# A change to a kernel

A Trainium2 kernel in raw Bass. Each change is traced through the code before it is run; then its result is given, and at the end why.

## The inputs

From the reference program:

~~~python
D_MODEL = 1024
BATCH = 1
SEQ = 256
DEPTH = 2
N_A = DEPTH // 2
N_B = DEPTH - N_A
CONV_WIDTH = 31
FFN_CONV_WIDTH = 3
D_FF = 2816
N_HEADS = 8
HEAD_DIM = D_MODEL // N_HEADS
WINDOWS = (128, 512, 2048)
DILATIONS = (1, 4, 16)
N_GROUPS = len(WINDOWS)
Q_WIDTH = N_GROUPS * N_HEADS * HEAD_DIM
BLOCK = 128
EPS = 1e-6
NEG_INF = -1e30
DEPTH_2 = 1
GRID_W = 64
CTX_LEN = 256
NH_M = 4
DQK_M = D_MODEL // 8
DV_M = D_MODEL // 4
MLSTM_CHUNK = 128
NH_D = 8
DH_D = D_MODEL // 16
Q_BLOCK = 128
ROPE_BASE = 10000.0
N_EXPERTS = 32
TOP_K = 4
D_FF_2 = D_MODEL
SWIGLU_LIMIT = 7.0
SWIGLU_ALPHA = 1.702
EXPERT_BLOCK = 128
NORM_EPS = 1e-6
SPLIT_SIZES = (NH_M * DQK_M, NH_M * DQK_M, NH_M * DV_M, 4 * NH_M, NH_M * DV_M,
               NH_D * 2 * DH_D, NH_D * 2 * DH_D, NH_D * 2 * DH_D, D_MODEL, D_MODEL)
IN_COLS = sum(SPLIT_SIZES)
_drawn_inputs = setup_inputs
def setup_inputs(seed=0):
    out = dict(first_inputs(seed))
    for name, value in second_inputs(seed + 1).items():
        if name != "x":
            out[name + "_2"] = value
    return out
def setup_inputs(seed=0):
    import zlib
    import numpy as np
    out = dict(_drawn_inputs(seed))
    spreads = {}
    factors = {'ffn_post_g': 3.363,
     'cm_b_in': 4.267,
     'cm_ln_b': 4.022,
     'kv_norm_g': 3.891,
     'ffn_dw_b': 4.194,
     'ctx_2': 2.962,
     'ada_b_2': 4.351,
     'norm1_g_2': 8.0,
     'norm2_g_2': 8.0,
     'mlstm_gate_b_2': 2.883,
     'mlstm_norm_g_2': 121.211,
     'diff_lambda_2': 8.0,
     'diff_norm_g_2': 40.819,
     'router_b_2': 36.247,
     'exp_b1_2': 38.282,
     'exp_b2_2': 200.0,
     'final_norm_g_2': 26.968}
    for name, (base, spread) in spreads.items():
        noise = np.random.default_rng([zlib.crc32(name.encode()), seed]).standard_normal(out[name].shape)
        drawn = base * np.exp(spread * noise) if base else spread * noise
        out[name] = jnp.asarray(drawn.astype(out[name].dtype))
    for name, factor in factors.items():
        out[name] = (out[name] * factor).astype(out[name].dtype)
    return out
~~~

## The kernel

This version passes the check below. Parts that the changes do not touch are left out, as marked.

~~~python
from contextlib import ExitStack
import numpy as np
import concourse.bass as bass
from concourse import mybir
P = 128
T = 256
D = 1024
KT = D // P
D_FF = 2816
FT = D_FF // P
TAPS = 31
GROUPS = 3
HEADS = 8
EXPERTS = 32
TOP_K = 4
CAP = 64
# ... lines 17 to 23 stand in the diff
UNIT_BANKS = 3
STAT = 3
WORK = 4
EPS = 1e-6
# ... lines 28 to 36 left out
AX = mybir.AxisListType
# ... lines 38 to 47 left out
FIRST_UNIT, SLABS_OF, UNITS_OF = {}, {}, {}
LOADS = []
_u = 0
for _n, _k, _w in SCHEDULE:
    FIRST_UNIT[_n], SLABS_OF[_n], UNITS_OF[_n] = _u, _k, _w
# ... lines 53 to 61 left out
SLAB_AT = {_at: _g for _g, _at in enumerate(LOADS)}
DENSE_SLABS, UNITS = len(LOADS), _u
# ... lines 64 to 127 left out
class Steps:
    def __init__(self, eng, sem):
        self.eng, self.sem, self.n, self.base = eng, sem, 0, 0
    def do(self, ins):
        self.n += 1
        ins.then_inc(self.sem, 1)
        return self.n
    def ended(self, upto=None):
        self.eng.wait_ge(self.sem, self.base + (self.n if upto is None else upto))
    def __call__(self, ins):
        self.do(ins)
        self.ended()
def build(nc, d_x, d_ctx, d_par, d_con, d_mmask, d_rows, d_gatew, d_routerw, d_b1, d_b2, d_cond, d_dense, d_experts, d_out):
    ctx = ExitStack()
    with ctx:
        sems = {}
        norms = ["n0", "ln", "n1", "n2", "n3", "n4", "n6", "n7", "n8", "nc", "n9"]
# ... lines 145 to 151 stand in the diff
            for i, s in enumerate(stages):
                shared[f"{s}_{kind}"] = (f"{kind}_from_{stages[0]}_on", i * count)
        def before(name):
            return shared.get(name, (name, 0))[1]
        def sem(name):
            name = shared.get(name, (name, 0))[0]
            if name not in sems:
                sems[name] = ctx.enter_context(nc.semaphore(name))
            return sems[name]
# ... lines 161 to 163 left out
        spare = sb("spare", 3 * SLAB)
        X = sb("X", KT * T)[:, :].rearrange("p (c t) -> p c t", c=KT)
# ... lines 166 to 169 left out
        arena = sb("arena", arena_n)
        small = sb("small", 512)
        banks = [ctx.enter_context(nc.psum_tensor(f"bank{i}", [P, 512], F32)) for i in range(8)]
        def C(name, n=128, at=0):
            return con[:, CON[name] + at:CON[name] + at + n]
        def par_col(name, i):
            return par[:, PAR[name] + i:PAR[name] + i + 1]
        def area(at, n):
            assert at + n <= arena_n, (at, n)
            return arena[:, at:at + n]
        def tiles(ap, c):
            return ap.rearrange("p (c t) -> p c t", c=c)
        ident, ones = C("ident"), C("ones")
        H = tiles(area(0, 2048), KT)
        SQ = tiles(area(2048, 2048), KT)
        RS = area(4096, 512)
        TMP = area(4608, 1024)
        NB = 5632
        PADW = TAPS - 1 + T
        G = tiles(area(NB, KT * PADW), KT)
# ... lines 190 to 207 left out
        UC = tiles(area(NB, 2048), KT)
# ... lines 209 to 227 left out
        DPT = tiles(area(NB, 1024), 4)
        GO, GA, SQM = (tiles(spare[:, SLAB * i:SLAB * (i + 1)], KT) for i in range(3))
        GB = tiles(area(NB + 6144, 2048), KT)
        YM = tiles(area(NB + 11264, 2048), KT)
# ... lines 232 to 258 stand in the diff
        EPS_COL = small[:, 120:121]
        EPS_D = small[:, 96:97]
        ONE_COL = small[:, 122:123]
        GS1 = tiles(small[:, 128:144], 8)
        GS2 = small[:, 144:152]
        LAM = small[:, 152:160]
# ... lines 265 to 279 stand in the diff
            eng.wait_ge(sem(f"unit{u % UNIT_BANKS}"), u // UNIT_BANKS + 1)
        def unit_half(eng, u, halves):
            eng.wait_ge(sem(f"read{u % UNIT_BANKS}"), 2 * (u // UNIT_BANKS) + halves)
        def read_sem(u):
# ... lines 284 to 287 left out
        def units_read(eng, name):
            last = FIRST_UNIT[name] + UNITS_OF[name]
            for u in range(last - UNIT_BANKS, last):
                unit_half(eng, u, 2)
# ... lines 292 to 295 left out
        def slab_used(eng, g):
            name, i = LOADS[g]
            if name == "ada":
                eng.wait_ge(sem("ada_done"), ada_products(i + 1))
            elif name == "gb":
                eng.wait_ge(sem("gb_done"), 2 * i + 2)
            elif UNITS_OF[name]:
                unit_ready(eng, FIRST_UNIT[name] + ((i + 1) * UNITS_OF[name] - 1) // SLABS_OF[name])
            else:
                eng.wait_ge(sem(name + "_slab"), before(name + "_slab") + i + 1)
        def extra_passes(eng):
# ... lines 307 to 319 stand in the diff
        for i in range(2):
            second.append((FIRST_UNIT["mq"] + i, [MQ[:, 2 * i + j, :] for j in range(2)]))
        for name, to in (("mk", MK), ("mv", MV), ("dq", DQ), ("dk", DK), ("dv", DV)):
# ... lines 323 to 336 left out
        def acc(c):
            return banks[WORK + c // 2][:, (c % 2) * T:(c % 2 + 1) * T]
        block = ctx.enter_context(nc.Block())
        @block.sync
        def _(sp):
            sp.dma_start(X, d_x).then_inc(sem("x_in"), 16)
# ... lines 343 to 348 stand in the diff
                    sp.dma_start(rows[:, :], d_rows).then_inc(sem("rows_in"), 16)
                    sp.dma_start(GW, d_gatew).then_inc(sem("gatew_in"), 16)
                if g == RING - 1:
                    sp.dma_start(CSR, tiles(d_cond, 2)).then_inc(sem("cond_in"), 16)
                if g == SLAB_AT["mq", 1]:
                    sp.wait_ge(sem("ffn1_out_slab"), before("ffn1_out_slab") + 11)
                    sp.dma_start(CT, d_ctx).then_inc(sem("ctx_in"), 16)
# ... lines 356 to 365 stand in the diff
            def expert_used(n, j):
                if j < 16:
# ... lines 368 to 396 stand in the diff
                w = slab(g).rearrange("p (k n) -> p k n", k=KT)
                slab_loaded(pe, g)
                if u >= UNIT_BANKS:
# ... lines 400 to 458 left out
            def attention():
                def scores(h):
                    if h:
                        pe.wait_ge(sem("att_masked"), 4 * h)
                    for qt, keys, ats in ((1, 256, (0, 256, 512)), (0, 128, (768, 896, 1024))):
                        for g in range(GROUPS):
                            at = ats[g]
# ... lines 466 to 585 left out
            for h in range(4):
# ... lines 587 to 609 left out
                for v in range(2):
                    for kt in range(4):
                        at = h * T + v * P
# ... lines 613 to 653 left out
                    pe.wait_ge(sem("d_out"), h)
# ... lines 655 to 658 left out
            def do_stat(first, end):
                for h in range(first, end):
                    pe.wait_ge(sem("do_sq"), before("do_sq") + h + 1)
# ... lines 662 to 665 left out
            pe.wait_ge(sem("d_out"), HEADS)
            stage("wa", HM, "a_out", count=1)
            do_stat(6, 8)
            stage("wa", HM, first=1, count=3)
# ... lines 670 to 709 stand in the diff
                    for c in range(4 * b, 4 * b + 4):
                        for t in range(2):
                            ins = nc.tensor.matmul(banks[4 + b][:, (c % 4) * P:(c % 4 + 1) * P], U2T[:, t, c * P:(c + 1) * P],
                                                   SEL[:, t, :], start=(t == 0), stop=(t == 1))
                    ins.then_inc(sem("gathered"), 1)
            def scatter(n):
                pe.wait_ge(sem("ye"), n * 2 + 1)
                pe.wait_ge(sem("sgt"), n + 1)
                for j in range(4):
                    pe.wait_ge(sem("scat_read"), n * 4 + (j + 1))
                    for c in (2 * j, 2 * j + 1):
# ... lines 721 to 742 stand in the diff
            def hidden(n):
                for c in range(4):
                    pe.wait_ge(sem("act"), n * 4 + (c + 3))
                    for j in range(2):
                        ins = nc.tensor.transpose(banks[6 + c // 2][:, (c % 2 * 2 + j) * P:(c % 2 * 2 + j + 1) * P],
# ... lines 748 to 789 stand in the diff
            scatter(n_end)
            pe.wait_ge(sem("scat_read"), n_end * 4 + 6)
            stat("n11", 0, mean)
        @block.scalar
        def _(act):
            def square(name, src, ready=None, sq=SQ):
                for c in range(KT):
                    if ready:
                        act.wait_ge(sem(ready), before(ready) + c + 1)
                    nc.scalar.activation(sq[:, c, :], src(c), ACT.Square).then_inc(sem(name + "_sq"), 1)
            def root(name, half):
                if before(name + "_root"):
                    act.wait_ge(sem(name + "_root"), before(name + "_root"))
                nc.scalar.activation(small[:, 121:122], EPS_COL, ACT.Sqrt)
                act.wait_ge(sem(name + "_sum"), before(name + "_sum") + 1)
                nc.scalar.activation(RS[:, half * T:(half + 1) * T], banks[STAT][:, half * T:(half + 1) * T],
                                     ACT.Sqrt, bias=EPS_COL).then_inc(sem(name + "_root"), 1)
            def ffn_in(layer):
                name = f"ffn{layer}_in"
                for j in range(FT + 1):
                    if j < FT:
# ... lines 811 to 814 left out
                        for half, buf in ((0, F_CA), (1, F_CG)):
                            c = half * FT + j
                            nc.scalar.activation(buf[:, j % 2, :], half_of(u, half), ACT.Identity,
                                                 bias=par_col("ffn_dw_b", layer * 44 + c),
# ... lines 819 to 824 left out
            def attention():
                def exps(h):
                    S, Pm, sm = A_S[h % 2], A_P[h % 2], A_SM[h % 2]
                    for i, (a, b) in enumerate(((0, 768), (768, 1152))):
# ... lines 829 to 831 left out
                        nc.scalar.activation(Pm[:, a:b], S[:, a:b], ACT.Exp, bias=sm[:, 2 + i:3 + i],
                                             accum_out=sm[:, 4 + i:5 + i]).then_inc(sem("att_exp"), 1)
# ... lines 834 to 851 left out
            for j in range(8):
                u = FIRST_UNIT["cm_in"] + j
                unit_ready(act, u)
                nc.scalar.activation(G[:, j, TAPS - 1:], half_of(u, 0), ACT.Identity,
                                     bias=par_col("cm_b_in", j)).then_inc(read_sem(u), 1)
                nc.scalar.activation(SG[:, j, :], half_of(u, 1), ACT.Sigmoid,
                                     bias=par_col("cm_b_in", 8 + j)).then_inc(read_sem(u), 1)
# ... lines 859 to 870 left out
            for j in range(8):
                u = FIRST_UNIT["cm_out"] + j // 2
                unit_ready(act, u)
                nc.scalar.activation(SQ[:, j, :], half_of(u, j % 2), ACT.Square,
                                     bias=par_col("cm_b_out", j)).then_inc(sem("n1_sq"), 1)
# ... lines 876 to 968 left out
            for h in range(HEADS):
# ... lines 970 to 978 left out
                nc.scalar.copy(DO[:, h, :], banks[2][:, 0:T]).then_inc(sem("d_out"), 1)
                act.wait_ge(sem("d_out"), h + 1)
                nc.scalar.activation(SQD[:, h, :], DO[:, h, :], ACT.Square).then_inc(sem("do_sq"), 1)
# ... lines 982 to 987 left out
            for b in range(4):
                act.wait_ge(sem("do_sum"), 1 if b < 3 else 2)
                nc.scalar.activation(RSD[:, 512 * b:512 * b + 512], banks[4 + b][:, :], ACT.Sqrt, bias=EPS_D,
                                     scale=(1.0 - LAM_INIT) ** -2).then_inc(sem("do_root"), 1)
            gate("ga", GA)
            gate("gb", GB)
            for c in range(KT):
                unit_half(act, FIRST_UNIT["wo"] + c // 2, c % 2 + 1)
# ... lines 996 to 1006 stand in the diff
                for b in range(2):
                    act.wait_ge(sem("gathered"), n * 2 + (b + 1))
                    nc.scalar.copy(XGT[:, 4 * b:4 * b + 4, :], tiles(banks[4 + b][:, :], 4)).then_inc(sem("xgt"), 1)
            def sigmoid(n, c):
# ... lines 1011 to 1017 stand in the diff
                act.wait_ge(sem("scattered"), n * 4 + 4)
                nc.scalar.copy(SGT, banks[4][:, 0:256]).then_inc(sem("sgt"), 1)
                sigmoid(n, 2)
                sigmoid(n, 3)
                spread(n + 1)
                act.wait_ge(sem("down"), n * 4 + 4)
                for b in range(2):
                    act.wait_ge(sem("act_t"), n * 2 + (b + 3))
                    nc.scalar.copy(ACTT[:, 4 * b:4 * b + 4, :], tiles(banks[6 + b][:, :], 4)).then_inc(sem("act_out"), 1)
                act.wait_ge(sem("down"), n * 4 + 8)
                for b in range(2):
# ... lines 1029 to 1036 stand in the diff
            V = nc.vector
            def rstd(name, half):
                dve.wait_ge(sem(name + "_root"), before(name + "_root") + 1)
                r = RS[:, half * T:(half + 1) * T]
# ... lines 1041 to 1112 left out
            def ada(first, end):
                for i in range(first, end):
                    slab_loaded(dve, SLAB_AT["ada", i])
                    w = tiles(slab(SLAB_AT["ada", i]), 2)
                    for j in range(2):
                        for v in range(2 if i < ADA_BOTH else 1):
# ... lines 1119 to 1121 left out
                            V.scalar_tensor_tensor(JUNK[:, n % 3, :], w[:, j, :], 1.0, CSR[:, v, :], ALU.mult, ALU.mult,
                                                   accum_out=MOD[:, 2 * i + j, v:v + 1]).then_inc(sem("ada_done"), 1)
# ... lines 1124 to 1319 left out
                V.tensor_tensor(HM[:, c, :], HM[:, c, :], GO[:, c, :], ALU.mult).then_inc(sem("a_out"), 1)
# ... lines 1321 to 1323 left out
                dve.wait_ge(sem("ga_sig"), c // 2 + 1)
                V.tensor_tensor(YM[:, c, :], GA[:, c, :], half_of(u, c % 2), ALU.mult).then_inc(read_sem(u), 1)
            for b in range(4):
                dve.wait_ge(sem("do_root"), b + 1)
# ... lines 1328 to 1332 left out
            for c in range(KT):
                me.ended(me.n - 3 + c // 2)
                V.scalar_tensor_tensor(DO[:, c, :], DO[:, c, :], par_col("d_norm", c), RSD[:, c * T:(c + 1) * T],
                                       ALU.mult, ALU.mult).then_inc(sem("b_out"), 1)
# ... lines 1337 to 1342 stand in the diff
                unit_ready(dve, u)
                if c >= 4:
                    dve.wait_ge(sem("ym"), c - 3)
                dve.wait_ge(sem("gb_sig"), c // 2 + 1)
                V.tensor_tensor(t[:, c % 4, :], GB[:, c, :], half_of(u, c % 2), ALU.mult).then_inc(read_sem(u), 1)
                unit_half(dve, u, c % 2 + 1)
                V.tensor_tensor(YM[:, c, :], YM[:, c, :], t[:, c % 4, :], ALU.add).then_inc(sem("ym"), 1)
            for c in range(KT):
                u = FIRST_UNIT["wo"] + c // 2
                unit_ready(dve, u)
                V.scalar_tensor_tensor(X[:, c, :], half_of(u, c % 2), MOD[:, 16 + c, 0:1], X[:, c, :], ALU.mult, ALU.add)\
                 .then_inc(read_sem(u), 1)
            units_read(dve, "wo")
# ... lines 1356 to 1440 stand in the diff
                moe.do(V.tensor_copy(POSC, POSA[:, :, bass.ds(n * 2, 4)]))
# ... lines 1442 to 1450 stand in the diff
                    dve.wait_ge(sem("act"), n * 4 + (c + 1))
                    dve.wait_ge(sem("up"), n * 8 + (2 * c + 2))
                    V.tensor_scalar(tiles(glu, 2), bank[:, :, 0, :], 7.0, None, ALU.min).then_inc(sem("up_read"), 1)
                    V.tensor_scalar(tiles(lin, 2), bank[:, :, 1, :], 7.0, -7.0, ALU.min, ALU.max)\
                     .then_inc(sem("up_read"), 1)
                    dve.wait_ge(sem("up_read"), n * 8 + (2 * c + 6))
                    moe(V.scalar_tensor_tensor(lin, lin, 1.0, glu, ALU.add, ALU.mult))
                    dve.wait_ge(sem("sig"), n * 4 + (c + 1))
                    if c == 0:
                        dve.wait_ge(sem("act_t"), n * 2 + 2)
                    V.tensor_tensor(ACTS[:, c, :], lin, sig, ALU.mult).then_inc(sem("act"), 1)
                    if c == 1:
                        add_scattered(n)
                dve.wait_ge(sem("up"), n * 8 + 8)
                one_hot((n + 1) % PAIRS)
                assert moe.n == MOE_STEPS
            passes(dve, body)
# ... lines 1468 to 1476 stand in the diff
    return w.reshape(KT, P, halves, n, 256 // halves).transpose(3, 1, 0, 2, 4).reshape(n, P, SLAB)
def columns(a):
    return np.ascontiguousarray(a).reshape(-1, P).T
# ... lines 1480 to 1528 left out
~~~

## The check

Each version is built for the chip and then run in the instruction-level simulator with its race detector on. The run must end, and the outputs must be finite and agree with the reference within bounds. A version can fail by a data race, a semaphore race, a deadlock, NaN or inf, wrong values, a read of memory that it has not written, or a refusal by the build. The simulator fills memory that was never written with NaN and refuses most reads of bytes that still belong to an earlier tile. The race detector takes semaphore waits and drains, with what follows from them, as order. Queue order serves between TensorE's matmuls and transposes, except in the row-tile case below; on another engine it does not order a compute instruction's write after an earlier compute instruction's read, whatever the distance. It also counts as data races, when nothing orders them, two engines on one PSUM bank and 32-partition quadrant, reads included; two matmuls from different row tiles of one tiling mode into one bank and quadrant; and two Pool instructions in which different Q7 cores both read or both write the same 16 partitions, the cores being counted from each operand's start partition. A wait on an engine's compute instruction covers its earlier compute instructions. Most reads of SBUF or PSUM bytes last written under another tensor's name are refused, padding included.

## Change 1, to the kernel above

~~~diff
--- before.py
+++ after.py
@@ -17,7 +17,7 @@
 PAIRS = EXPERTS // 2
 SLAB = 2048
 RING = 5
-EXPERT_RING = 12
+EXPERT_RING = 16
 ADA_SLABS = 24
 ADA_BOTH = 8
 ADA_EARLY = 12
@@ -145,7 +145,7 @@
         shared = {}
         for kind, count, stages in (
                 ("sq", KT, norms + ["hm", "do", "n10", "n11"]), ("sum", 1, norms + ["n10", "n11"]),
-                ("root", 1, norms + ["n10", "n11"]), ("x", KT, ["n1", "n3", "n6", "n8", "n11"]),
+                ("root", 1, norms + ["n10", "n11"]), ("x", KT, ["n1", "n3", "n6", "n8"]),
                 ("h", KT, ["n0", "n2", "n4", "n5", "n7", "n11"]), ("h", KT, ["ln", "nc", "n9", "n10"]),
                 ("p", KT, ["nc", "n9", "n10"]), ("tap", 2 * FT, ["ffn0", "ffn1"]), ("silu", FT, ["ffn0", "ffn1"]),
                 ("act", FT, ["ffn0", "ffn1"]), ("out_slab", FT // 2, ["ffn0", "ffn1"])):
@@ -232,27 +232,28 @@
         RSM = area(NB + 8192, 1024)
         RSD = area(NB + 14336, 2048)
         SQD = SQM
-        U2T = tiles(area(NB, 2048), 2)
-        YACC = tiles(area(NB + 2048, 2048), KT)
-        XGT = tiles(area(NB + 4096, 1024), KT)
-        GL, LN, SGM = (tiles(area(NB + 5120 + 512 * i, 512), 2) for i in range(3))
-        ACTT = tiles(area(NB + 6656, 1024), 8)
-        YE = area(NB + 7680, 1024)
-        SGT = area(NB + 8704, 256)
-        SEL = tiles(area(NB + 8960, 256), 2)
-        SELG = tiles(area(NB + 9216, 256), 2)
+        XGT = tiles(area(0, 1024), KT)
+        ACTT = tiles(area(1024, 1024), 8)
+        GL, LN, SGM = (tiles(area(2048 + 512 * i, 512), 2) for i in range(3))
+        SEL = tiles(area(3584, 256), 2)
+        SELG = tiles(area(3840, 256), 2)
+        MO = 4608
+        U2T = tiles(area(NB + 6144, 2048), 2)
+        ACTS = tiles(area(NB + 8192, 1024), 4)
+        YE = area(NB + 9216, 1024)
+        SGT = area(NB + 10240, 256)
+        RW = SGT.rearrange("p (k n) -> p k n", k=KT)
         NCOL = 4 * EXPERTS + 2
-        POSA = tiles(area(NB + 9472, 2 * NCOL), 2)
-        GATA = tiles(area(NB + 9472 + 2 * NCOL, 2 * NCOL), 2)
-        MO = NB + 9472 + 4 * NCOL
+        POSA = tiles(area(NB + 10496, 2 * NCOL), 2)
+        GATA = tiles(area(NB + 10496 + 2 * NCOL, 2 * NCOL), 2)
         POSC = tiles(area(MO + 32, 8), 2)
         GATC = tiles(area(MO + 40, 4), 2)
         NEXT = arena[:, MO + 44:MO + 45].bitcast(I32)
         SR = [area(MO + 64 + 64 * i, 64) for i in range(9)]
-        GTT = arena[0:EXPERTS, MO + 640:MO + 896]
-        MORE = [spare[:, SLAB * i:SLAB * (i + 1)] for i in range(3)] + [area(NB + 11264 + SLAB * i, SLAB) for i in range(4)]
-        B2 = arena[0:EXPERTS, NB + 19456:NB + 20480]
-        ACTS = tiles(area(NB + 19456, 1024), 4)
+        LGT = arena[0:EXPERTS, MO + 640:MO + 896]
+        MORE = [area(NB + at, SLAB) for at in (0, 2048, 4096, 17408, 19456, 13312, 15360)]
+        MORE += [spare[:, SLAB * i:SLAB * (i + 1)] for i in range(3)]
+        LAST_SLOT = area(NB + 11264, SLAB)
         B1 = arena[0:EXPERTS, NB + 21504:NB + 23552]
         ONEH = arena[0:EXPERTS, MO + 896:MO + 1024]
         MOD = tiles(small[:, 0:96], 48)
@@ -265,15 +266,18 @@
         LW = small[:, 160:288]
         DMX, DNM, DDEN, DREC = ([small[:, 288 + 8 * i + 4 * b:292 + 8 * i + 4 * b] for b in range(2)] for i in range(4))
         GW = small[:, 320:448].rearrange("p (k n) -> p k n", k=KT)
-        RW = area(NB + 20480, 256).rearrange("p (k n) -> p k n", k=KT)
         def slab(g):
             return ring[:, (g % RING) * SLAB:(g % RING + 1) * SLAB]
         def expert_slab(j):
             q = j % EXPERT_RING
-            return slab(DENSE_SLABS + q) if q < RING else MORE[q - RING]
+            if q < len(MORE):
+                return MORE[q]
+            return slab(DENSE_SLABS + q - len(MORE)) if in_ring(q) else LAST_SLOT
+        def in_ring(q):
+            return len(MORE) <= q < len(MORE) + RING
         def slot_sem(j):
             q = j % EXPERT_RING
-            return sem(f"slab{(DENSE_SLABS + q) % RING if q < RING else q}")
+            return sem(f"slab{(DENSE_SLABS + q - len(MORE)) % RING}" if in_ring(q) else f"slot{q}")
         def slab_loaded(eng, g):
             eng.wait_ge(sem(f"slab{g % RING}"), 16 * (g // RING + 1))
         def unit_ready(eng, u):
@@ -307,13 +311,15 @@
             eng.wait_ge(sem("extra"), 1)
             return eng.value_load(NEXT[0:1, 0:1], min_val=0, max_val=3)
         def passes(eng, body, first=None):
-            with eng.Fori(0 if first is None else first, PAIRS) as p:
-                body(p)
+            with eng.Fori(0 if first is None else first, PAIRS // 2) as m:
+                for odd in range(2):
+                    body(m * 2, odd)
             extra = extra_passes(eng)
             loaded[eng] = extra
             with eng.If(extra > 0):
-                with eng.Fori(PAIRS, (extra + 1) * PAIRS) as n:
-                    body(n)
+                with eng.Fori(PAIRS // 2, (extra + 1) * (PAIRS // 2)) as m:
+                    for odd in range(2):
+                        body(m * 2, odd)
         def total_pairs(eng):
             return (loaded[eng] + 1) * PAIRS
         second = []
@@ -343,6 +349,8 @@
             first = CON["upto"]
             sp.dma_start(con[:, 0:first], d_con[:, 0:first]).then_inc(sem("con_in"), 16)
             sp.dma_start(par[:, :], d_par).then_inc(sem("par_in"), 16)
+            def first_load(j):
+                sp.dma_start(expert_slab(j), d_experts[j]).then_inc(slot_sem(j), 16)
             for g in range(DENSE_SLABS):
                 if g == 2:
                     sp.dma_start(con[:, first:NCON], d_con[:, first:NCON]).then_inc(sem("tables_in"), 16)
@@ -356,10 +364,24 @@
                 if g == SLAB_AT["dk", 0]:
                     sp.wait_ge(sem("n9_sum"), before("n9_sum") + 1)
                     sp.dma_start(MMASK, tiles(d_mmask, 4)).then_inc(sem("mmask_in"), 16)
-                if g == SLAB_AT["wa", 0]:
+                if g == SLAB_AT["wb", 1]:
                     sp.wait_ge(sem("d_pv"), HEADS)
+                    for j in range(5):
+                        first_load(j)
+                if g == SLAB_AT["wo", 0]:
+                    sp.wait_ge(sem("b_out"), KT)
+                    for j in range(5, 7):
+                        first_load(j)
+                    sp.wait_ge(sem("a_out"), KT)
+                    first_load(7)
+                    sp.wait_ge(sem("do_root"), 4)
+                    first_load(8)
+                    units_read(sp, "wa")
+                    first_load(9)
                     sp.dma_start(RW, d_routerw).then_inc(sem("routerw_in"), 16)
-                    sp.dma_start(B2, d_b2).then_inc(sem("b2_in"), 16)
+                if g == SLAB_AT["wo", 2]:
+                    sp.wait_ge(sem("ye"), 1)
+                    sp.dma_start(YE[0:EXPERTS, :], d_b2).then_inc(sem("b2_in"), 16)
                 if g >= RING:
                     slab_used(sp, g - RING)
                 sp.dma_start(slab(g), d_dense[g]).then_inc(sem(f"slab{g % RING}"), 16)
@@ -368,29 +390,31 @@
                     sp.wait_ge(sem("up"), n * 8 + (j // 2 + 1))
                 else:
                     sp.wait_ge(sem("down"), n * 4 + (4 + (j - 16) // 2 + 1))
-            for j in range(24):
-                if j < RING:
-                    slab_used(sp, DENSE_SLABS + j - RING)
-                elif j < EXPERT_RING:
-                    unit_ready(sp, FIRST_UNIT["wo"] + 3)
-                else:
-                    expert_used(0, j - EXPERT_RING)
-                sp.dma_start(expert_slab(j), d_experts[j]).then_inc(slot_sem(j), 16)
-                if j == RING:
-                    sp.dma_start(B1, d_b1).then_inc(sem("b1_in"), 16)
-            def body(n):
-                p = n % PAIRS
-                for j in range(24):
+            unit_ready(sp, FIRST_UNIT["wb"] + 3)
+            sp.dma_start(B1, d_b1).then_inc(sem("b1_in"), 16)
+            for r in range(RING):
+                slab_used(sp, DENSE_SLABS + r - RING)
+                first_load(len(MORE) + r)
+            unit_ready(sp, FIRST_UNIT["wo"] + 3)
+            first_load(EXPERT_RING - 1)
+            for j in range(EXPERT_RING, 48):
+                expert_used((j - EXPERT_RING) // 24, (j - EXPERT_RING) % 24)
+                first_load(j)
+            def body(p, odd):
+                for j in range(24 * odd, 24 * odd + 24):
                     if j < EXPERT_RING:
-                        expert_used(n - 1, j + 24 - EXPERT_RING)
+                        back = j + 48 - EXPERT_RING
+                        expert_used(p - 2 + back // 24, back % 24)
                     else:
-                        expert_used(n, j - EXPERT_RING)
-                    src = d_experts[bass.ds(p * 24 + j, 1)].rearrange("o p n -> (o p) n")
+                        back = j - EXPERT_RING
+                        expert_used(p + back // 24, back % 24)
+                    src = d_experts[bass.ds(p % PAIRS * 24 + j, 1)].rearrange("o p n -> (o p) n")
                     sp.dma_start(expert_slab(j), src).then_inc(slot_sem(j), 16)
             passes(sp, body, 1)
-            sp.wait_ge(sem("n11_h"), before("n11_h") + KT)
-            sp.dma_start(d_out, H).then_inc(sem("out_done"), 16)
-            sp.wait_ge(sem("out_done"), 16)
+            for c in range(0, KT, 2):
+                sp.wait_ge(sem("n11_h"), before("n11_h") + c + 2)
+                sp.dma_start(d_out[:, c:c + 2, :], H[:, c:c + 2, :]).then_inc(sem("out_done"), 16)
+            sp.wait_ge(sem("out_done"), 64)
         @block.tensor
         def _(pe):
             def product(u, g, src, token_major=False, wait_chunk=None):
@@ -670,40 +694,37 @@
             stage("wb", DO, "b_out")
             stage("wo", YM, "ym")
             stat("n10", 1, mean)
-            pe.wait_ge(sem("do_root"), 4)
-            for t in range(2):
-                for c in range(KT):
-                    if t == 0:
-                        pe.wait_ge(sem("n10_h"), before("n10_h") + c + 1)
-                    ins = nc.tensor.transpose(banks[4 + 2 * t + c // 4][:, (c % 4) * P:(c % 4 + 1) * P],
-                                              H[:, c, t * P:(t + 1) * P], ident)
-                    if c % 4 == 3:
-                        ins.then_inc(sem("u2_tr"), 1)
             units_read(pe, "wo")
             pe.wait_ge(sem("routerw_in"), 16)
+            for k in range(KT):
+                pe.wait_ge(sem("n10_h"), before("n10_h") + k + 1)
+                ins = nc.tensor.matmul(banks[0][0:EXPERTS, 0:T], RW[:, k, :], H[:, k, :], start=(k == 0), stop=(k == KT - 1))
+            ins.then_inc(sem("logits_t"), 1)
+            pe.wait_ge(sem("do_root"), 4)
+            def turn_tokens(b):
+                for c in range(4 * (b % 2), 4 * (b % 2) + 4):
+                    ins = nc.tensor.transpose(banks[4 + b][:, (c % 4) * P:(c % 4 + 1) * P],
+                                              H[:, c, b // 2 * P:(b // 2 + 1) * P], ident)
+                ins.then_inc(sem("u2_tr"), 1)
+            turn_tokens(0)
+            pe.wait_ge(sem("lgt"), 1)
             for t in range(2):
-                for k in range(KT):
-                    ins = nc.tensor.matmul(banks[0][:, 32 * t:32 * t + 32], H[:, k, t * P:(t + 1) * P], RW[:, k, :],
-                                           start=(k == 0), stop=(k == KT - 1))
+                ins = nc.tensor.transpose(banks[2][:, 32 * t:32 * t + 32], LGT[:, t * P:(t + 1) * P],
+                                          ident[0:EXPERTS, 0:EXPERTS])
             ins.then_inc(sem("logits"), 1)
-            pe.wait_ge(sem("chosen"), 2)
-            M0, M1 = SR[0][:, 0:32], SR[0][:, 32:64]
-            nc.tensor.matmul(banks[1][:, 0:32], C("before"), M0, start=True, stop=True)
-            nc.tensor.matmul(banks[1][:, 32:64], ones, M0, start=True, stop=False)
-            nc.tensor.matmul(banks[1][:, 32:64], C("before"), M1, start=False, stop=True)
-            nc.tensor.matmul(banks[1][:, 64:96], ones, M0, start=True, stop=False)
-            nc.tensor.matmul(banks[1][:, 64:96], ones, M1, start=False, stop=True).then_inc(sem("places"), 1)
-            pe.wait_ge(sem("gate_w"), 2)
+            for b in range(1, 4):
+                turn_tokens(b)
+            pe.wait_ge(sem("chosen"), 1)
+            M0 = SR[0][:, 0:32]
+            nc.tensor.matmul(banks[1][:, 0:64], C("before"), SR[0], start=True, stop=False, skip_group_check=True)
+            for to in (32, 64):
+                nc.tensor.matmul(banks[1][:, to:to + 32], ones, M0, start=False, stop=to == 32, skip_group_check=True)
+            nc.tensor.matmul(banks[1][:, 64:96], ones, SR[0][:, 32:64], start=False, stop=True, skip_group_check=True)\
+                .then_inc(sem("places"), 1)
+            pe.wait_ge(sem("gate_w"), 1)
             for t in range(2):
                 ins = nc.tensor.transpose(banks[2][0:EXPERTS, t * P:(t + 1) * P], SR[1][:, 32 * t:32 * t + 32], ident)
             ins.then_inc(sem("gate_t"), 1)
-            pe.wait_ge(sem("gtt"), 1)
-            pe.wait_ge(sem("b2_in"), 16)
-            pe.wait_ge(sem("u2_out"), 4)
-            for c in range(KT):
-                ins = nc.tensor.matmul(acc(c), B2[:, c * P:(c + 1) * P], GTT, start=True, stop=True)
-                if c % 2:
-                    ins.then_inc(sem("b2_done"), 1)
             def gather(n):
                 pe.wait_ge(sem("sel"), n + 1)
                 for b in range(2):
@@ -721,22 +742,23 @@
                         ins = nc.tensor.matmul(banks[6 + j % 2][:, (c % 2) * T:(c % 2 + 1) * T], YE[:, c * P:(c + 1) * P],
                                                SGT, start=True, stop=True)
                     ins.then_inc(sem("scattered"), 1)
-            def expert_loaded(n, j):
+            def expert_loaded(p, j):
                 q = j % EXPERT_RING
-                earlier = (DENSE_SLABS + q) // RING if q < RING else 0
-                pe.wait_ge(slot_sem(j), n * (16 * 24 // EXPERT_RING) + 16 * (earlier + j // EXPERT_RING + 1))
-            def up(n, first, end):
+                earlier = (DENSE_SLABS + q - len(MORE)) // RING if in_ring(q) else 0
+                pe.wait_ge(slot_sem(j), p * (16 * 24 // EXPERT_RING) + 16 * (earlier + j // EXPERT_RING + 1))
+            def up(p, odd, first, end):
+                n = p + odd
                 for i in range(first, end):
                     if i % 2 == 0:
                         pe.wait_ge(sem("up_read"), n * 8 + (i + 2))
                     for e in range(2):
                         o = banks[i // 2 % 2][e * CAP:(e + 1) * CAP, i % 2 * T:(i % 2 + 1) * T]
                         nc.tensor.matmul(o, ONEH[:, e * CAP:(e + 1) * CAP], B1[:, i * T:(i + 1) * T], start=True, stop=False)
-                        expert_loaded(n, 2 * i + e)
+                        expert_loaded(p, 24 * odd + 2 * i + e)
                     for k in range(KT):
                         for e in range(2):
                             o = banks[i // 2 % 2][e * CAP:(e + 1) * CAP, i % 2 * T:(i % 2 + 1) * T]
-                            w = expert_slab(2 * i + e).rearrange("p (k n) -> p k n", k=KT)
+                            w = expert_slab(24 * odd + 2 * i + e).rearrange("p (k n) -> p k n", k=KT)
                             ins = nc.tensor.matmul(o, XGT[:, k, e * CAP:(e + 1) * CAP], w[:, k, :],
                                                    start=False, stop=(k == KT - 1))
                     ins.then_inc(sem("up"), 1)
@@ -748,42 +770,45 @@
                                                   ACTS[:, c, j * P:(j + 1) * P], ident)
                     if c % 2:
                         ins.then_inc(sem("act_t"), 1)
-            def down(n):
+            def down(p, odd):
+                n = p + odd
                 pe.wait_ge(sem("ye"), n * 2 + 1)
                 for i in range(4):
                     for e in range(2):
-                        expert_loaded(n, 16 + 2 * i + e)
+                        expert_loaded(p, 24 * odd + 16 + 2 * i + e)
                     if i % 2 == 0:
                         pe.wait_ge(sem("act_out"), n * 2 + (i // 2 + 1))
                     for kk in range(2):
                         k = 2 * i + kk
                         for half in range(2):
                             for e in range(2):
-                                w = expert_slab(16 + 2 * i + e).rearrange("p (k n) -> p k n", k=2)
+                                w = expert_slab(24 * odd + 16 + 2 * i + e).rearrange("p (k n) -> p k n", k=2)
                                 ins = nc.tensor.matmul(banks[2 + half][e * CAP:(e + 1) * CAP, :],
                                                        ACTT[:, k, e * CAP:(e + 1) * CAP],
                                                        w[:, kk, half * 512:(half + 1) * 512], start=(k == 0), stop=(k == 7))
                     ins.then_inc(sem("down"), 1)
-            def body(n):
+            def body(p, odd):
+                n = p + odd
                 pe.wait_ge(sem("hot"), n * 2 + 2)
                 pe.wait_ge(sem("xgt"), n * 2 + 2)
-                up(n, 0, 4)
+                up(p, odd, 0, 4)
                 scatter(n)
                 pe.wait_ge(sem("selg"), n + 1)
                 for t in range(2):
                     ins = nc.tensor.transpose(banks[4][:, t * P:(t + 1) * P], SELG[:, t, :], ident)
                 ins.then_inc(sem("selg_t"), 1)
-                up(n, 4, 8)
+                up(p, odd, 4, 8)
                 pe.wait_ge(sem("sgt"), n + 2)
                 gather(n + 1)
                 pe.wait_ge(sem("scat_read"), n * 4 + 6)
                 hidden(n)
-                down(n)
+                down(p, odd)
             pe.sem_inc(sem("down"), 4)
             pe.sem_inc(sem("act_t"), 2)
             pe.wait_ge(sem("b1_in"), 16)
+            pe.wait_ge(sem("b2_in"), 16)
             pe.sem_inc(sem("selg_t"), 1)
-            pe.wait_ge(sem("b2_read"), 4)
+            pe.wait_ge(sem("u2_out"), 4)
             gather(0)
             passes(pe, body)
             n_end = total_pairs(pe)
@@ -996,11 +1021,13 @@
                 nc.scalar.activation(SQ[:, c, :], X[:, c, :], ACT.Square).then_inc(sem("n10_sq"), 1)
             root("n10", 1)
             shifted("n10", 0, 24, H)
+            act.wait_ge(sem("logits_t"), 1)
+            nc.scalar.copy(LGT, banks[0][0:EXPERTS, 0:T]).then_inc(sem("lgt"), 1)
             for b in range(4):
                 act.wait_ge(sem("u2_tr"), b + 1)
                 nc.scalar.copy(U2T[:, b // 2, (b % 2) * 512:(b % 2 + 1) * 512], banks[4 + b][:, :]).then_inc(sem("u2_out"), 1)
+            act.wait_ge(sem("top"), 1)
             for t in range(2):
-                act.wait_ge(sem("top"), t + 1)
                 nc.scalar.activation(SR[1][:, 32 * t:32 * t + 32], SR[2][:, 32 * t:32 * t + 32], ACT.Exp,
                                      bias=SR[5][:, 4 + t:5 + t]).then_inc(sem("gate_exp"), 1)
             def spread(n):
@@ -1011,7 +1038,8 @@
                 act.wait_ge(sem("up_read"), n * 8 + (2 * c + 5))
                 act.wait_ge(sem("act"), n * 4 + (c + 1))
                 nc.scalar.activation(SGM[:, c % 2, :], GL[:, c % 2, :], ACT.Sigmoid, scale=1.702).then_inc(sem("sig"), 1)
-            def body(n):
+            def body(p, odd):
+                n = p + odd
                 sigmoid(n, 0)
                 sigmoid(n, 1)
                 act.wait_ge(sem("selg_t"), n + 2)
@@ -1029,8 +1057,14 @@
                     nc.scalar.copy(YE[:, 512 * b:512 * b + 512], banks[2 + b][:, :]).then_inc(sem("ye"), 1)
             spread(0)
             passes(act, body)
-            square("n11", lambda c: X[:, c, :], "n11_x")
-            root("n11", 0)
+            n_end = total_pairs(act)
+            act.wait_ge(sem("n11_root"), before("n11_root"))
+            nc.scalar.activation(small[:, 121:122], EPS_COL, ACT.Sqrt)
+            for c in range(KT):
+                act.wait_ge(sem("scat_read"), n_end * 4 + (3 + c // 2))
+                nc.scalar.activation(SQ[:, c, :], X[:, c, :], ACT.Square).then_inc(sem("n11_sq"), 1)
+            act.wait_ge(sem("n11_sum"), before("n11_sum") + 1)
+            nc.scalar.activation(RS[:, 0:T], banks[STAT][:, 0:T], ACT.Sqrt, bias=EPS_COL).then_inc(sem("n11_root"), 1)
         @block.vector
         def _(dve):
             me = Steps(dve, sem("dve_steps"))
@@ -1337,6 +1371,7 @@
             for c in range(2, KT):
                 gated_a(c)
             units_read(dve, "wa")
+            V.memset(YE, 0.0).then_inc(sem("ye"), 1)
             t = tiles(TMP, 4)
             for c in range(KT):
                 u = FIRST_UNIT["wb"] + c // 2
@@ -1356,85 +1391,91 @@
             modulated("n10", rstd("n10", 1), X, lambda c: GS2[:, c:c + 1], H)
             me.do(V.memset(POSA[:, :, :], -1.0))
             me.do(V.memset(GATA[:, :, :], 0.0))
-            me(V.memset(SR[3][:, 32:64], 1.0))
+            me.do(V.memset(SR[3][:, 32:64], 1.0))
+            for e in range(2):
+                V.tensor_copy(ONEH[:, e * CAP:(e + 1) * CAP], ident[0:EXPERTS, e:e + 1].to_broadcast([EXPERTS, CAP]))\
+                    .then_inc(sem("hot"), 1)
+            me.ended()
             dve.wait_ge(sem("logits"), 1)
-            me(V.tensor_tensor(tiles(SR[2], 2), tiles(banks[0][:, 0:64], 2),
+            halves = lambda a: tiles(a, 2)
+            wide = lambda a: a.to_broadcast([P, 2, EXPERTS])
+            best = SR[3][:, 0:16].rearrange("p (t n) -> p t n", t=2)
+            need = SR[5][:, 2:4]
+            me(V.tensor_tensor(halves(SR[2]), halves(banks[2][:, 0:64]),
                                rows[:, 272:304].unsqueeze(1).to_broadcast([P, 2, EXPERTS]), ALU.add))
             for t in range(2):
-                at = slice(32 * t, 32 * t + 32)
-                logit, best = SR[2][:, at], SR[3][:, 8 * t:8 * t + 8]
-                me(V.max(best, logit))
-                V.tensor_scalar(SR[5][:, 4 + t:5 + t], best[:, 0:1], -1.0, None, ALU.mult).then_inc(sem("top"), 1)
-                me.do(V.tensor_scalar(SR[4][:, at], logit, best[:, 3:4], None, ALU.is_gt))
-                me(V.tensor_scalar(SR[6][:, at], logit, best[:, 3:4], None, ALU.is_equal))
-                me(V.tensor_reduce(SR[5][:, t:t + 1], SR[4][:, at], AX.X, ALU.add))
-                me.do(V.tensor_scalar(SR[5][:, 2 + t:3 + t], SR[5][:, t:t + 1], -1.0, float(TOP_K), ALU.mult, ALU.add))
-                me(V.tensor_tensor_scan(SR[7][:, at], SR[3][:, 32:64], SR[6][:, at], 0.0, ALU.mult, ALU.add))
-                me(V.scalar_tensor_tensor(SR[8][:, at], SR[7][:, at], SR[5][:, 2 + t:3 + t], SR[6][:, at],
-                                          ALU.is_le, ALU.mult))
-                V.tensor_tensor(SR[0][:, at], SR[4][:, at], SR[8][:, at], ALU.add).then_inc(sem("chosen"), 1)
+                me.do(V.max(best[:, t, :], SR[2][:, 32 * t:32 * t + 32]))
+            me.ended()
+            V.tensor_scalar(SR[5][:, 4:6], best[:, :, 0], -1.0, None, ALU.mult).then_inc(sem("top"), 1)
+            me.do(V.tensor_tensor(halves(SR[4]), halves(SR[2]), wide(best[:, :, 3:4]), ALU.is_gt))
+            me.do(V.tensor_tensor(halves(SR[6]), halves(SR[2]), wide(best[:, :, 3:4]), ALU.is_equal))
+            me.ended(me.n - 1)
+            me.do(V.tensor_reduce(SR[5][:, 0:2], halves(SR[4]), AX.X, ALU.add))
+            me.ended(me.n - 1)
             for t in range(2):
-                at = slice(32 * t, 32 * t + 32)
-                dve.wait_ge(sem("chosen"), t + 1)
-                dve.wait_ge(sem("gate_exp"), t + 1)
-                me(V.scalar_tensor_tensor(SR[7][:, at], SR[1][:, at], 1.0, SR[0][:, at], ALU.mult, ALU.mult,
-                                          accum_out=SR[5][:, 6 + t:7 + t]))
-                me(V.reciprocal(SR[5][:, 8 + t:9 + t], SR[5][:, 6 + t:7 + t]))
-                V.tensor_scalar(SR[1][:, at], SR[7][:, at], SR[5][:, 8 + t:9 + t], None, ALU.mult)\
-                 .then_inc(sem("gate_w"), 1)
+                me.do(V.tensor_tensor_scan(SR[7][:, 32 * t:32 * t + 32], SR[3][:, 32:64], SR[6][:, 32 * t:32 * t + 32],
+                                           0.0, ALU.mult, ALU.add))
+            me.ended(me.n - 2)
+            me.do(V.tensor_scalar(need, SR[5][:, 0:2], -1.0, float(TOP_K), ALU.mult, ALU.add))
+            me.ended()
+            me(V.tensor_tensor(halves(SR[8]), halves(SR[7]), wide(need.unsqueeze(2)), ALU.is_le))
+            me(V.tensor_tensor(SR[8], SR[8], SR[6], ALU.mult))
+            V.tensor_tensor(SR[0], SR[4], SR[8], ALU.add).then_inc(sem("chosen"), 1)
+            dve.wait_ge(sem("chosen"), 1)
+            dve.wait_ge(sem("gate_exp"), 2)
+            me(V.tensor_tensor(SR[7], SR[1], SR[0], ALU.mult))
+            me(V.tensor_reduce(SR[5][:, 6:8], halves(SR[7]), AX.X, ALU.add))
+            me(V.reciprocal(SR[5][:, 8:10], SR[5][:, 6:8]))
+            V.tensor_tensor(halves(SR[1]), halves(SR[7]), wide(SR[5][:, 8:10].unsqueeze(2)), ALU.mult)\
+                .then_inc(sem("gate_w"), 1)
             dve.wait_ge(sem("places"), 1)
-            full = SR[5][:, 16:17]
-            me(V.tensor_reduce(full, banks[1][:, 64:96], AX.X, ALU.max))
-            me(V.tensor_scalar(SR[5][:, 17:18], full, float(CAP), None, ALU.is_gt))
-            me(V.scalar_tensor_tensor(SR[5][:, 18:19], full, 2.0 * CAP, SR[5][:, 17:18], ALU.is_gt, ALU.add))
-            V.scalar_tensor_tensor(NEXT, full, 3.0 * CAP, SR[5][:, 18:19], ALU.is_gt, ALU.add).then_inc(sem("extra"), 1)
-            for t in range(2):
-                me.do(V.scalar_tensor_tensor(SR[8][:, 32 * t:32 * t + 32], banks[1][:, 32 * t:32 * t + 32], 1.0,
-                                             SR[0][:, 32 * t:32 * t + 32], ALU.add, ALU.mult))
-            me.ended()
-            for r in range(4):
-                me.do(V.tensor_scalar(POSA[:, :, 32 * r:32 * r + 32], tiles(SR[8], 2), -1.0 - CAP * r, None, ALU.add))
-                if r == 0:
-                    dve.wait_ge(sem("gate_w"), 2)
-                me.do(V.tensor_copy(GATA[:, :, 32 * r:32 * r + 32], tiles(SR[1], 2)))
-            dve.wait_ge(sem("gate_t"), 1)
-            V.tensor_copy(GTT, banks[2][0:EXPERTS, 0:256]).then_inc(sem("gtt"), 1)
-            me.ended()
-            moe = Steps(dve, sem("moe_steps"))
-            def select(to, cols, weight=None, signal=None):
+            me(V.scalar_tensor_tensor(SR[8], banks[1][:, 0:64], 1.0, SR[0], ALU.add, ALU.mult))
+            me(V.tensor_scalar(POSA[:, :, 0:32], halves(SR[8]), -1.0, None, ALU.add))
+            def select(to, at, cols, weight=None, signal=None):
                 for t in range(2):
                     for e in range(2):
-                        ins = V.tensor_scalar(to[:, t, e * CAP:(e + 1) * CAP], C("slot", CAP), POSC[:, t, cols + e:cols + e + 1],
+                        ins = V.tensor_scalar(to[:, t, e * CAP:(e + 1) * CAP], C("slot", CAP), at[:, t, cols + e:cols + e + 1],
                                               weight[:, t, e:e + 1] if weight is not None else None, ALU.is_equal,
                                               ALU.mult if weight is not None else ALU.bypass)
                         if t and e:
                             ins.then_inc(sem(signal), 1)
+            select(SEL, POSA, 0, signal="sel")
+            full = SR[5][:, 16:17]
+            me.do(V.memset(SGT, 0.0))
+            me.do(V.tensor_reduce(full, banks[1][:, 64:96], AX.X, ALU.max))
+            me.ended()
+            me(V.tensor_scalar(SR[5][:, 17:18], full, float(CAP), None, ALU.is_gt))
+            me(V.scalar_tensor_tensor(SR[5][:, 18:19], full, 2.0 * CAP, SR[5][:, 17:18], ALU.is_gt, ALU.add))
+            V.scalar_tensor_tensor(NEXT, full, 3.0 * CAP, SR[5][:, 18:19], ALU.is_gt, ALU.add).then_inc(sem("extra"), 1)
+            dve.wait_ge(sem("gate_t"), 1)
+            V.tensor_copy(SGT[0:EXPERTS, :], banks[2][0:EXPERTS, 0:256]).then_inc(sem("sgt"), 1)
+            dve.wait_ge(sem("gate_w"), 1)
+            for r in range(4):
+                if r:
+                    me.do(V.tensor_scalar(POSA[:, :, 32 * r:32 * r + 32], halves(SR[8]), -1.0 - CAP * r, None, ALU.add))
+                me.do(V.tensor_copy(GATA[:, :, 32 * r:32 * r + 32], halves(SR[1])))
+            me.ended()
+            moe = Steps(dve, sem("moe_steps"))
             def one_hot(p):
                 for e in range(2):
                     V.tensor_copy(ONEH[:, e * CAP:(e + 1) * CAP], ident[0:EXPERTS, bass.ds(p * 2 + e, 1)]
                                   .to_broadcast([EXPERTS, CAP])).then_inc(sem("hot"), 1)
-            me(V.tensor_copy(POSC[:, :, 2:4], POSA[:, :, 0:2]))
-            select(SEL, 2, signal="sel")
-            one_hot(0)
-            for b in range(4):
-                dve.wait_ge(sem("b2_done"), b + 1)
-                V.tensor_copy(YACC[:, 2 * b:2 * b + 2, :], tiles(banks[4 + b][:, :], 2)).then_inc(sem("b2_read"), 1)
-            V.memset(YE, 0.0).then_inc(sem("ye"), 1)
-            V.memset(SGT, 0.0).then_inc(sem("sgt"), 1)
             dve.sem_inc(sem("up_read"), 4)
             dve.sem_inc(sem("act"), 2)
             dve.sem_inc(sem("scat_read"), 2)
             dve.sem_inc(sem("moe_steps"), 1)
-            dve.wait_ge(sem("b2_read"), 4)
             dve.wait_ge(sem("sel"), 1)
             MOE_STEPS = 6
             def add_scattered(n):
                 dve.wait_ge(sem("scat_read"), n * 4 + 2)
                 for j in range(4):
                     dve.wait_ge(sem("scattered"), n * 4 + (j + 1))
-                    V.tensor_tensor(YACC[:, 2 * j:2 * j + 2, :], YACC[:, 2 * j:2 * j + 2, :],
-                                    tiles(banks[6 + j % 2][:, :], 2), ALU.add).then_inc(sem("scat_read"), 1)
-            def body(n):
+                    for c in (2 * j, 2 * j + 1):
+                        ins = V.scalar_tensor_tensor(X[:, c, :], banks[6 + j % 2][:, c % 2 * T:(c % 2 + 1) * T],
+                                                     MOD[:, 40 + c, 0:1], X[:, c, :], ALU.mult, ALU.add)
+                    ins.then_inc(sem("scat_read"), 1)
+            def body(p, odd):
+                n = p + odd
                 moe.n, moe.base = 0, n * MOE_STEPS + 1
                 dve.wait_ge(sem("sel"), n + 1)
                 moe.ended(0)
@@ -1442,9 +1483,9 @@
                 moe.do(V.tensor_copy(GATC, GATA[:, :, bass.ds(n * 2, 2)]))
                 moe.ended()
                 dve.wait_ge(sem("selg_t"), n + 1)
-                select(SELG, 0, GATC, "selg")
+                select(SELG, POSC, 0, GATC, "selg")
                 dve.wait_ge(sem("gathered"), n * 2 + 2)
-                select(SEL, 2, signal="sel")
+                select(SEL, POSC, 2, signal="sel")
                 for c in range(4):
                     glu, lin, sig = GL[:, c % 2, :], LN[:, c % 2, :], SGM[:, c % 2, :]
                     bank = banks[c % 2][:, :].rearrange("p (i g n) -> p i g n", i=2, g=2)
@@ -1468,9 +1509,6 @@
             n_end = total_pairs(dve)
             add_scattered(n_end)
             dve.wait_ge(sem("scat_read"), n_end * 4 + 6)
-            for c in range(KT):
-                V.scalar_tensor_tensor(X[:, c, :], YACC[:, c, :], MOD[:, 40 + c, 0:1], X[:, c, :], ALU.mult, ALU.add)\
-                 .then_inc(sem("n11_x"), 1)
             normed("n11", rstd("n11", 0), lambda c: ("final", c))
 def slabs(w, halves=1):
     n = w.shape[1] // 256
~~~

### Trace

1. The diff, in order:
 - `EXPERT_RING` goes from 12 to 16; `"n11"` leaves the shared `x` counter.
 - The MoE buffers move. XGT, ACTT, GL/LN/SGM, SEL and SELG go to arena 0..4096 (over H and SQ), and `MO` goes to 4608 (over TMP). U2T, ACTS, YE and SGT go to NB+6144..10496, with RW on SGT. YACC, B2 and GTT disappear. `MORE` has ten slots, plus `LAST_SLOT`.
 - `slot_sem` and `expert_slab` are renumbered; `passes` unrolls by two.
 - On sync: early `first_load(j)` calls at `wb,1` and `wo,0`; b2 goes into YE; steady-state loads use period 48; the output is stored in four pieces.
 - On PE: transposed logits in bank 0, transposes into bank 2, one shared group in bank 1, no b2 product.
 - On ACT: LGT copy, one `top` wait, n11 squares on `scat_read`.
 - On DVE: YE memset, routing on both halves, SGT seeded with gates, scatter added into X.

2. Slot arithmetic. q 0..9 is `MORE`, 10..14 the ring, 15 `LAST_SLOT`. In `body`, j=0 gives back=32, so `expert_used(p-1, 8)`; global tile 32 of the previous 48 has slot 32%16=0. For j=15, back=47 gives (p-1, 23), slot 15. For j=16, back=0 gives (p, 0); for j=47, back=31 gives (p+1, 7), whose slot is 15. The semaphore rises by 3·16 per two pairs, that is `p*(16*24//16)`=24p, or 48 at p=2. The source index peaks at 14·24+47=383. This closes.

3. Does the initial loading deadlock? Tiles 0..15 fill sixteen slots, so `up(0)` can finish. Tile 16 waits `up`>=1, and tile 47 waits on pair 1's `up` piece 3, which needs tiles 24..31, issued earlier. No cycle among these lines.

4. The early loads need each target to be dead. `MORE` is `(0, 2048, 4096, 17408, 19456, 13312, 15360)` in NB, followed by `spare[0]`, `spare[1]`, `spare[2]`. Thus j=7 is spare 0..2048, j=8 is spare 2048..4096, and j=9 is spare 4096..6144. From `GO, GA, SQM = (tiles(spare[:, SLAB * i:SLAB * (i + 1)], KT) for i in range(3))`, these are GO, GA and SQM/SQD in that order.

5. Tile 7 into GO: sync waits `a_out`>=8. Each increment is on `V.tensor_tensor(HM[:, c, :], HM[:, c, :], GO[:, c, :], ALU.mult)`, the printed reader of GO. The eighth completion ends those reads.

6. Tile 8 into GA: is GA dead at `sp.wait_ge(sem("do_root"), 4)`? `do_root` is raised by ACT's square roots into RSD. The lines after that ACT loop are `gate("ga", GA)` and `gate("gb", GB)`, so ACT's GA work follows the root. On DVE, GA is read by `V.tensor_tensor(YM[:, c, :], GA[:, c, :], half_of(u, c % 2), ALU.mult)` inside `gated_a(c)`.

7. Might the other waits cover those reads? DVE waits `do_root`, forms RSD, emits the eight `b_out` instructions, and only then runs `for c in range(2, KT): gated_a(c)`. So `b_out`>=8 says nothing of GA[2..7]. `a_out`>=8 covers the HM products, which PE consumes in wa before DVE's unit reads. `do_root`>=4 precedes the gate. The wait that does cover GA, `units_read(sp, "wa")`, comes after `first_load(8)`.
 With numbers: sync has b_out=8, a_out=8, do_root=4 and issues `sp.dma_start(expert_slab(8), d_experts[8])`. It writes all of GA while DVE still owes six reads at c=2..7. Nothing orders the DMA after them.

8. Could the ring wait for wo's slab delay this? `slab_used(sp, g - RING)` for `wo,0` is tested after this block in the loop. For earlier g in this order it shows at most that some product was ready, not that DVE read unit wa's last column. `read_sem` increments are what `units_read` needs, and sync asks for them one line too late. The DMA's own semaphore protects tile 8's consumer, not GA.

9. Tile 9 into SQM waits `units_read(sp, "wa")`. SQD is read by the do statistics, which feed `do_sum` and so `do_root`; it was already dead at `do_root`>=4. So the two waits fit the other slots: `do_root` matches SQM and the wa reads match GA, yet the indices are 8=GA and 9=SQM. The suspicion of step 6 stands.

10. Tiles 5 and 6 (NB+13312..17408) cover RSD, read by the `b_out` instructions; `b_out`>=8 closes that. DO's and HM's addresses are left out, as are most tenants under tiles 0..4.

11. YE: the memset raises `ye` to 1, b2's DMA waits for it, and PE waits `b2_in`, so rows 32..127 are zero and rows 0..31 hold b2. RW shares SGT: logits_t, lgt and logits precede the SGT memset. `me.ended()` orders the memset before the 32-row copy, which raises `sgt` to 1. These close.

12. Bank 1: the first matmul, over columns 0..63, has start; those after have start=False. Columns 32..63 add ones·M0 to before·M1. Columns 64..95 have clear bits, since the PSUM page of the Trainium skill states that a first_mm clears the whole bank's bits on the quadrants that the matmul writes, here all of them, so ones·M0 overwrites and ones·M1 adds. Right values.

13. XGT and ACTT over H: ACT's first XGT copy waits `gathered`, raised by PE after its H transposes. SQ over GL..SELG at the end: ACT's first square waits `n_end*4+3`, which follows PE's scatter, gather and hidden. X[c] is added in pairs and c=7 waits +6; the counts agree. Closed.

14. TMP now holds SR, NEXT and ONEH. The printed TMP readers in the wb loop end before `ym`, on which PE's wo depends; DVE's `units_read(dve, "wo")` covers them. Whether `modulated` or `normed` touches TMP is left out.

15. Weighing: the DMA of expert tile 8 into GA, before ACT's gating and DVE's six remaining reads are ordered, holds on every schedule as an unordered pair, and it comes before any MoE work. Wrong data could follow too, but the detector should meet the missing order first. The forecast is a data race on spare 2048..4096.

Verdict before the run: it fails with a data race (chance of passing: 6 in 100).

### Result

The version failed with a data race.

~~~text
RaceCondition: Single-core race (core 0)
WRITE(spare) without proper synchronization with prior op READ(spare) which is DVE instruction #1071, but this WRITE is only synchronized with DVE instructions through #1070. The current op is SDMA packets on HWDGE queue of SP (qSPDynamicHW) engines 0,1,2,3,4,5,6,7,8,9,10,11,12,13,14,15 (#199 on engine 0).
Prior Instruction I-10604 : DVE TensorTensor wait:S[ga_sig]>=2 out=[dt.float32@arena_set+17408:[[29400, 128], [1, 256]]] in=[dt.float32@spare_set+2560:[[6144, 128], [1, 256]], dt.float32@bank1_set:[[512, 128], [1, 256]]] op=AluOpType.mult  update:S[read1]++1
Current Instruction I-434 :  SP DMACopy wait:S[do_root]>=4 out=[dt.float32@spare_set+2048:[[6144, 128], [1, 2048]]] in=[dt.float32@in_experts_set+2097152:[[2048, 128], [1, 2048]]] queue=qSPDynamicHW mode=Copy oob_is_err=True cce_op=AluOpType.bypass single_packet=False ant_dge_precooked=True  update:S[slot8]+=16
~~~

## Trying a fix

Steps 6 to 9 found this fault. DVE #1071, reading spare+2560 with update read1, is `gated_a(2)` reading GA[2]. Sync's I-434 writes spare+2048, tile 8, after only `do_root`>=4. Both spare loads must follow the wa reads, so `units_read(sp, "wa")` belongs before `first_load(8)`.

~~~diff
--- before.py
+++ after.py
@@ -376,6 +376,6 @@
                     first_load(7)
                     sp.wait_ge(sem("do_root"), 4)
+                    units_read(sp, "wa")
                     first_load(8)
-                    units_read(sp, "wa")
                     first_load(9)
                     sp.dma_start(RW, d_routerw).then_inc(sem("routerw_in"), 16)
~~~

The wa reads are raised by the very DVE instructions that read GA, so tile 8 now follows all of them, and tile 9 keeps both of its waits. No count changes. Sync already awaited the same reads before loading wo's first slab, so no new wait cycle arises. The risk is a later fault hidden so far: the routing, the tenants of TMP in left-out lines, or the MoE loops, which this run had not reached. Chance of passing: 72 in 100.

The patched version passed the check.

The run confirms that the missing wait on GA's wa reads was the fault; the patched version was not run on a chip. The patch cures it and gives up tile 8's issue before those reads. In the cause, "after only `do_root`>=4" is false: sync had also waited `b_out`>=8 and `a_out`>=8. "Both spare loads must follow the wa reads" overstates: of tiles 8 and 9, tile 8 alone must, since SQM was dead at `do_root`>=4.

## Why change 1 failed

The deciding rule comes from the stated check: a DMA's write needs a path of waits or drains from a compute instruction's earlier read of the same bytes. A DMA into a reused buffer must therefore follow the last compute reads of those bytes, through a count that their reader raises or through a chain of waits that leads back to it.

Before the change, sync issued the loads into `spare` only after `unit_ready(sp, FIRST_UNIT["wo"] + 3)`. PE's wo product waits `ym`, which DVE raises after its GA reads.

A chip is exposed too (not run). The architecture page of the Trainium skill states that the engines run in parallel and synchronize only through semaphores, so expert weights could replace gates still to be read.

The trace in hindsight. The trace's forecast was right, for the right cause. Step 7 decided it, with step 4's slot map. Step 9's remark that the wa reads match GA is what the patched version supplies for tile 8.

The slot counts, the source index 383, and the waits for tiles 16 and 47 recount correctly.

The pass settles, for the simulator, what steps 10 and 14 left to unprinted lines: most tenants under tiles 0..4, and whether `modulated` or `normed` conflicts with the new tenants of TMP. It also supports steps 11 to 13. No second fault was named.

To carry over. When loads are moved earlier into reused buffers, find for each destination slot a wait that comes before its load and confirm that this wait follows the last reads of those bytes; one wait may serve several slots. Two waits in the wrong order can each look plausible while attached to the wrong buffer.
